# A change to a kernel

A Trainium2 kernel in raw Bass. Each change is traced through the code before it is run; then its result is given, and at the end why.

## The inputs

From the reference program:

~~~python
D_MODEL = 1024
BATCH = 1
SEQ = 256
DEPTH = 2
N_A = DEPTH // 2
N_B = DEPTH - N_A
POOL_WINDOWS = (2, 4, 8, 16)
POOL_GROUP = D_MODEL // len(POOL_WINDOWS)
N_HEADS = 16
HEAD_DIM = 64
N_KV_GROUPS = 4
HEADS_PER_GROUP = N_HEADS // N_KV_GROUPS
CMP_STRIDE = 16
CMP_LEN = 2 * CMP_STRIDE
CMP_HIDDEN = 128
SLC_BLOCK = 64
N_SELECT = 16
WINDOW = 512
Q_BLOCK = 64
N_BRANCH = 3
ROPE_THETA = 500000.0
ROT_DIM = HEAD_DIM // 4
D_FF = 2816
CONV_W = 3
PLE_DIM = 256
EPS = 1e-6
NEG = -1e30
FORCE_SCORE = 1e4
GRID_W = 64
CTX_LEN = 256
N_MOD = 6
SSD_HEADS = 16
SSD_HEAD_DIM = 64
SSD_INNER = SSD_HEADS * SSD_HEAD_DIM
SSD_GROUPS = 4
SSD_STATE = 128
SSD_CONV = 5
SSD_CHUNK = 128
SSD_BC = SSD_GROUPS * SSD_STATE
SSD_CONV_DIM = SSD_INNER + 2 * SSD_BC
SSD_STATE_COLS = SSD_CONV_DIM + 2 * SSD_HEADS
CF_CH = 1024
CF_KERNEL = 31
AB_IN = SSD_INNER + SSD_STATE_COLS + 2 * CF_CH
AB_OUT = SSD_INNER + CF_CH
HG_HEADS = 8
HG_DK = 128
HG_DV = D_MODEL // HG_HEADS
HG_KEY = HG_HEADS * HG_DK
def setup_inputs(seed=0):
    out = dict(first_inputs(seed))
    for name, value in second_inputs(seed + 1).items():
        if name != "x":
            out[name + "_2"] = value
    return out
def setup_inputs(seed=0):
    import zlib
    import numpy as np
    out = dict(_drawn_inputs(seed))
    spreads = {}
    factors = {'cmp_pos_k': 4.206,
     'cf_dw_b_2': 3.074,
     'cf_ln_b_2': 3.688,
     'hg_lb_2': 19.452,
     'norm_kv': 2.987,
     'ssd_conv_b_2': 3.086}
    for name, (base, spread) in spreads.items():
        noise = np.random.default_rng([zlib.crc32(name.encode()), seed]).standard_normal(out[name].shape)
        drawn = base * np.exp(spread * noise) if base else spread * noise
        out[name] = jnp.asarray(drawn.astype(out[name].dtype))
    for name, factor in factors.items():
        out[name] = (out[name] * factor).astype(out[name].dtype)
    return out
~~~

## The kernel

This version passes the check below. Parts that the changes do not touch are left out, as marked.

~~~python
from contextlib import ExitStack, contextmanager
import numpy as np
import concourse.bass as bass
from concourse import mybir
F32 = mybir.dt.float32
F32R = mybir.dt.float32r
BF16 = mybir.dt.bfloat16
I32 = mybir.dt.int32
U32 = mybir.dt.uint32
ALU = mybir.AluOpType
ACT = mybir.ActivationFunctionType
AX = mybir.AxisListType
# ... lines 13 to 15 left out
T = 256
# ... lines 17 to 19 left out
RING = 12
TILES = 8
WINDOWS = (2, 4, 8, 16)
MAXWIN = max(WINDOWS)
HEADS, HD, GROUPS = 16, 64, 4
HPG = HEADS // GROUPS
PAIRED_HEADS = [(2 * j + half) * HPG + r for j in range(GROUPS // 2) for r in range(HPG) for half in range(2)]
ROT = HD // 4
CMP_STRIDE, CMP_LEN = 16, 32
NCMP = T // CMP_STRIDE - 1
# ... lines 30 to 36 stand in the diff
    yield sems
    nc.clear_and_free_semaphores(sems)
    nc.all_engine_barrier(sem_only=True)
class Kit:
    def __init__(self, nc, ctx, weights, n_slots):
        self.nc, self.ctx = nc, ctx
        self.weights, self.n_slots = weights, n_slots
        self.next_slot = 0
        self.ring = self.sb("ring", [P, RING, TILES, P])
        self.ps = ctx.enter_context(nc.psum_tensor("ps", [P, 8, 512], F32))
        self.landed = [ctx.enter_context(nc.semaphore(f"slot_landed{i}")) for i in range(RING)]
# ... lines 48 to 50 left out
        first = self.next_slot
        self.next_slot += n
        return first
    def prefill(self, sp):
        for n in range(RING):
            sp.dma_start(self.ring[:, n], self.weights[n]).then_inc(self.landed[n], 16)
    def refill(self, sp, first, count, used, per=1, mult=1, base=0):
        count = max(0, min(count, self.n_slots - RING - first))
        rounds = count // RING
        def one(s, i):
            n = first + s
            at = n % RING
            sp.wait_ge(used, i * (RING // per * mult) + base + (s // per + 1) * mult)
            sp.dma_start(self.ring[:, at], self.weights[n + RING + i * RING]).then_inc(self.landed[at], 16)
        if rounds > 1:
            with sp.Fori(0, rounds) as i:
                for s in range(RING):
                    one(s, i)
        else:
            rounds = 0
        for s in range(rounds * RING, count):
            one(s, 0)
    def slot(self, pe, n, i=0):
# ... lines 74 to 89 stand in the diff
    squared, summed, rooted, _ = sems
    for t in range(KD):
        act.activation(k.sq[:, t, 0:n], x[:, t, :], ACT.Square).then_inc(squared, 1)
    act.wait_ge(summed, 1)
    act.activation(k.root[:, 0:n], k.ps[:, NORM_BANK, 0:n], ACT.Sqrt, scale=1.0 / D, bias=k.eps[:, 0:1]).then_inc(rooted, 1)
def norm_tensor(k, pe, sems, n):
    squared, summed, _, _ = sems
    for t in range(KD):
        pe.wait_ge(squared, t + 1)
        mm = pe.matmul(k.ps[:, NORM_BANK, 0:n], k.ones[:, :], k.sq[:, t, 0:n], start=(t == 0), stop=(t == KD - 1))
    mm.then_inc(summed, 1)
def norm_vector(k, dve, sems, x, h, gain, n):
    _, _, rooted, normed = sems
    dve.wait_ge(rooted, 1)
    dve.reciprocal(k.rstd[:, 0:n], k.root[:, 0:n])
# ... lines 105 to 108 left out
def constants(k, loads):
# ... lines 110 to 114 left out
    k.root = k.sb("root", [P, T2])
# ... lines 116 to 132 left out
def pool_mixer(k, x, gain, scale, rcount_in):
    nc = k.nc
    first = k.take(2)
    with ExitStack() as local:
# ... lines 137 to 141 left out
        with stage_semaphores(nc, "pool", *NORM_SEMS, "loaded", "u_ready", "mixed") as sems, \
# ... lines 143 to 152 left out
            def _(dve):
# ... lines 154 to 159 left out
                for gi, w in enumerate(WINDOWS):
# ... lines 161 to 167 left out
                    dve.tensor_tensor(u[:, t0:t0 + gt, :], u[:, t0:t0 + gt, :], hp[:, t0:t0 + gt, MAXWIN:],
                                      ALU.subtract).then_inc(u_ready, 1)
# ... lines 170 to 188 left out
    (w_hi, w_lo), (x_hi, x_lo) = w, x
    pe.matmul(out, w_hi, x_hi, start=start, stop=False)
    pe.matmul(out, w_hi, x_lo, start=False, stop=False)
    return pe.matmul(out, w_lo, x_hi, start=False, stop=stop)
def conv_ffn(k, x, gain, taps, name):
    nc = k.nc
    DOWN_PAIRS = KF // 2
    first = k.take(2 * (KF + DOWN_PAIRS))
    YB = 2
    WB = 2
    with ExitStack() as local:
        def sb(nm, shape, dtype=F32):
            return local.enter_context(nc.sbuf_tensor(f"{name}_{nm}", shape, dtype))
        h_hi = sb("h_hi", [P, KD, T], F32R)
        h_lo = sb("h_lo", [P, KD, T], F32R)
        hid = sb("hid", [P, 2, KF, T], F32R)
        y = k.h[:, 0:2 * YB, T:T2].rearrange("p (b h) t -> p b h t", h=2)
        w_hi = sb("w_hi", [P, WB, 2, TILES, P], F32R)
        w_lo = sb("w_lo", [P, WB, 2, TILES, P], F32R)
        with stage_semaphores(nc, name, *NORM_SEMS, "rounded", "h_split", "used", "w_rounded", "w_split", "based", "conved", "gated",
                              "made", "hid_rounded", "hidden", "summed_down") as sems, \
                nc.Block(name=name, no_gpsimd_drain=True) as block:
            norm, (rounded, h_split, used, w_rounded, w_split, based, conved, gated, made, hid_rounded, hidden, down_done) \
                = sems[:4], sems[4:]
            @block.sync
            def _(sp):
                k.refill(sp, first, 2 * (KF + DOWN_PAIRS), w_split, per=2)
            def matmul(pe, out, q, half, t, xt, start, stop):
                w = (w_hi[:, q % WB, half, t, :], w_lo[:, q % WB, half, t, :])
                return product_of_parts(pe, out, w, xt, start, stop)
            @block.tensor
            def _(pe):
# ... lines 221 to 235 stand in the diff
                    for half in range(2):
                        c = 2 * q + half
                        pe.wait_ge(hidden, c + 1 + YB)
                        for m in range(KD):
                            mm = matmul(pe, k.ps[:, m, 0:T], q + KF, half, m, (hid[:, 0, c, :], hid[:, 1, c, :]),
                                        c == 0, c == KF - 1)
                            if c == KF - 1:
                                mm.then_inc(down_done, 1)
                    if q < DOWN_PAIRS - 1:
# ... lines 245 to 310 stand in the diff
def ple(k, x, gain, p_in, name):
    nc = k.nc
    KP = PLE // P
    proj_slots, gate_slots = k.take(2), k.take(KD)
    with ExitStack() as local:
        pt = local.enter_context(nc.sbuf_tensor(f"{name}_p", [P, KP, T], F32))
        proj = local.enter_context(nc.sbuf_tensor(f"{name}_proj", [P, KD, T], F32))
        gate = local.enter_context(nc.sbuf_tensor(f"{name}_gate", [P, 2, T], F32))
        with stage_semaphores(nc, name, *NORM_SEMS, "loaded", "projected", "kept", "product", "gated", "applied") as sems, \
                nc.Block(name=name, no_gpsimd_drain=True) as block:
            norm, (loaded, projected, kept, product, gated, applied) = sems[:4], sems[4:]
# ... lines 322 to 327 left out
            def _(pe):
                pe.wait_ge(loaded, 16)
                for m in range(KD):
                    w = k.slot(pe, proj_slots + m // 4)
# ... lines 332 to 337 left out
                for m in range(KD):
                    if m >= 2:
                        pe.wait_ge(gated, m - 1)
# ... lines 341 to 345 left out
            def _(act):
                norm_scalar(k, act, norm, x, T)
                act.wait_ge(projected, KD)
                for m in range(KD):
                    act.activation(proj[:, m, :], k.ps[:, m // 2, m % 2 * T:(m % 2 + 1) * T], ACT.Copy).then_inc(kept, 1)
                for m in range(KD):
# ... lines 352 to 354 left out
                    act.activation(gate[:, m % 2, :], k.ps[:, 4 + m % 2, 0:T], ACT.Sigmoid).then_inc(gated, 1)
            @block.vector
            def _(dve):
                norm_vector(k, dve, norm, x, k.h[:, :, 0:T], gain, T)
                for m in range(KD):
                    dve.wait_ge(gated, m + 1)
                    dve.wait_ge(kept, m + 1)
# ... lines 362 to 364 left out
def nsa(k, x, gain_kv, gain_q, pos, rope, gate_w_in, cmp_w1_in, cmp_small_in, masks_in, modulated):
    nc = k.nc
    first, o_slots = k.take(20), k.take(KD * (1 + MOD_PER))
# ... lines 368 to 372 left out
    with local:
# ... lines 374 to 377 left out
        with ExitStack() as tmp:
# ... lines 379 to 414 left out
            with stage_semaphores(nc, "nsa", *NORM_SEMS, "loaded", "w1_loaded", "cleared", "q_normed", "used", "angled", "sined",
# ... lines 416 to 620 left out
                def _(act):
# ... lines 622 to 648 left out
                    def exps(m):
# ... lines 650 to 655 left out
                        for qt, to, bank, nk in ((0, s0, S0, P), (1, s1, S1, T)):
                            act.wait_ge(topped, 2 * m + qt + 1)
                            for half in range(2):
                                for br in range(2):
                                    ex = act.activation(to[:, at, half, br, :], k.ps[:, bank + half, br * nk:(br + 1) * nk], ACT.Exp,
                                                        bias=top[:, qt, half, br:br + 1], accum_out=total[:, qt, half, 1 + br:2 + br])
# ... lines 662 to 815 left out
def linear_residual(k, name, first, inp, n, x, x_cols, modulated):
    nc = k.nc
    cond, bias, mods, weights, gains = modulated
# ... lines 819 to 893 left out
def first_block_arrays(a):
# ... lines 895 to 900 left out
    for i in range(2):
# ... lines 902 to 904 left out
        taps = np.concatenate([a["ffn_conv"][i], a["ffn_conv_b"][i][None]], 0)
# ... lines 906 to 946 left out
TT = T2 // P
SH, SP_, SG, SN = 16, 64, 4, 128
SREP = SH // SG
XBC = (SH * SP_ + 2 * SG * SN) // P
XS_TILES = SH * SP_ // P
SCONV, CFK = 5, 31
GRID = 64
ROWS = T // GRID
GH, GC = 8, 64
# ... lines 956 to 959 left out
KE = DEXP // P
# ... lines 961 to 985 left out
        mm = pe.matmul(k.ps[j * MOD_CG:(j + 1) * MOD_CG, bank, :], padded[:, t, :], of[:, at % D:at % D + MOD_RUN],
                       start=(t == 0), stop=(t == KD - 1))
# ... lines 988 to 990 left out
        mm = pe.transpose(k.ps[:, bank, q * P:(q + 1) * P], rows[:, q * P:(q + 1) * P], k.ident[:, :])
    return mm
def mod_keep(k, dve, n, bank, bias, mods, weights, gains):
    layer, third = divmod(n, MOD_BANKS)
    for q in range(MOD_RUN // P):
# ... lines 996 to 998 left out
        last = dve.tensor_tensor(mods[:, layer, tiles, :], of, b, ALU.add)
    for which, scale in ((0, 1), (1, 4)):
        if scale // 2 == third:
# ... lines 1002 to 1005 left out
            last = dve.tensor_tensor(o, o, weights[which][:, layer * KD:(layer + 1) * KD].unsqueeze(2).broadcast_to([P, KD, 2]),
# ... lines 1007 to 1016 left out
def mod_norm_shift(k, act, segs, shift, made, ready, col_major=False):
# ... lines 1018 to 1040 left out
def mod_norm_high(k, act, shift, made, h_hi, rounded, by_column=False):
    for t in range(KD):
        for j in range(SEGS):
            act.wait_ge(made, t * SEGS + j + 1)
            act.activation(segment(h_hi, t, j, by_column), token_order(k, t, j, by_column), ACT.Identity,
                           bias=shift[:, t, j:j + 1]).then_inc(rounded, 1)
def mod_norm_split(k, dve, norm, x, gain, shift, made, rounded, h_hi, h_lo, h_split, by_column=False):
# ... lines 1048 to 1050 left out
    for t in range(KD + 1):
# ... lines 1052 to 1056 left out
        if t:
            for j in range(SEGS):
                dve.wait_ge(rounded, (t - 1) * SEGS + j + 1)
                last = dve.scalar_tensor_tensor(segment(h_lo, t - 1, j, by_column), token_order(k, t - 1, j, by_column),
                                                shift[:, t - 1, j:j + 1], segment(h_hi, t - 1, j, by_column), ALU.add, ALU.subtract)
            last.then_inc(h_split, 1)
def even_in(k, x, col, gain, shift, zs, xbc, dt, cond, padded, mod_bias, mods, weights, gains):
# ... lines 1064 to 1072 left out
    HALF = TILES // 2
# ... lines 1074 to 1078 left out
    with ExitStack() as local:
        def sb(name, shape, dtype=F32):
            return local.enter_context(nc.sbuf_tensor(f"even_{name}", shape, dtype))
        WB = 3
        h_hi = sb("h_hi", [P, KD, T2], F32R)
        h_lo = sb("h_lo", [P, KD, T2], F32R)
        w_hi = sb("w_hi", [P, WB, HALF, P], F32R)
        w_lo = sb("w_lo", [P, WB, HALF, P], F32R)
        raw = sb("dt_raw", [P, 2, TT * 32])
        scaled = (k.root, k.rstd)
        with stage_semaphores(nc, "even_in", *NORM_SEMS, "made", "rounded", "h_split", "used", "w_rounded", "w_split",
# ... lines 1090 to 1101 left out
            def whole(step, after):
# ... lines 1103 to 1162 left out
            def _(act):
                def split(g):
                    if g < 2 * NM:
                        n, half = divmod(g, 2)
                        act.wait_ge(used, g + 1)
                        act.copy(w_hi[:, g % WB].rearrange("p a f -> p (a f)"),
                                 k.slot(act, at_slot[n])[:, half * HALF:(half + 1) * HALF, :].rearrange("p a f -> p (a f)")
                                 ).then_inc(w_rounded, 1)
# ... lines 1171 to 1179 left out
                def scale_taps(n):
                    take_rows(n)
                    at, upto = [max(0, len(shared) * (i - FROM) // (NM - FROM)) for i in (n, n + 1)]
                    for i in range(at, upto):
# ... lines 1184 to 1190 left out
                        if j == CFK // 2:
                            sc = act.activation(cf[:, m, :], u[:, m, :], ACT.Identity, scale=ftaps[:, m, j:j + 1],
                                                bias=ftaps[:, m, CFK:CFK + 1])
# ... lines 1194 to 1222 left out
                for m in range(XBC):
# ... lines 1224 to 1226 left out
                    act.activation(xbc[:, m, :], k.ps[:, n % BANKS, :], ACT.Identity, scale=ctaps[:, m, SCONV // 2:SCONV // 2 + 1],
                                   bias=ctaps[:, m, SCONV:SCONV + 1]).then_inc(based, 1)
# ... lines 1229 to 1253 left out
            def _(dve):
                def split(g):
                    if g < 2 * NM:
                        n, half = divmod(g, 2)
                        dve.wait_ge(w_rounded, g + 1)
                        dve.tensor_tensor(w_lo[:, g % WB], k.ring[:, at_slot[n] % RING, half * HALF:(half + 1) * HALF, :],
                                          w_hi[:, g % WB], ALU.subtract).then_inc(w_split, 1)
# ... lines 1261 to 1294 left out
                def step_logs():
                    dve.wait_ge(dt_product, 1)
                    bias = col("dt_bias").unsqueeze(1).broadcast_to([P, TT, 32])
# ... lines 1298 to 1320 left out
                steps = 8 + XBC
                for n in range(steps):
# ... lines 1323 to 1326 left out
                    else:
                        m, bank = n - 8, (16 + n) % BANKS
                        for j in (0, 1, 3, 4):
                            s = j - SCONV // 2
                            lo, hi = max(0, -s), max(0, s)
                            last = dve.scalar_tensor_tensor(
# ... lines 1333 to 1340 left out
def ssd(k, col, tri, dt, zs, xbc):
# ... lines 1342 to 1348 left out
    with ExitStack() as local:
# ... lines 1350 to 1363 left out
        with stage_semaphores(nc, "ssd_prep", "a_ready", "la_ready", "cleared", "turned", "kept", "summed", "across", "rounded",
                              "ended") as sems, nc.Block(name="ssd_prep", no_gpsimd_drain=True) as block:
            a_ready, la_ready, cleared, turned, kept, summed, across, rounded, ended = sems
# ... lines 1367 to 1450 left out
        with stage_semaphores(nc, "ssd", "rows", "expd", "mixed", "summed", "added", "xdt_made", "xw_made", "faded") as sems, \
# ... lines 1452 to 1456 left out
            def _(pe):
# ... lines 1458 to 1473 left out
                def back(u):
# ... lines 1475 to 1502 left out
            def _(act):
                for u, (s, d, c, g) in enumerate(units):
# ... lines 1505 to 1507 left out
                    for h in range(SREP):
                        ex = act.activation(seg[:, u % 2, h, :], k.ps[:, u % 2, h * P:(h + 1) * P], ACT.Exp,
                                            bias=nacum[:, c, d, g * SREP + h:g * SREP + h + 1])
# ... lines 1511 to 1535 left out
            def _(dve):
                def spread(i):
                    s, d, c, _ = units[i * SG]
                    if i >= 2:
                        dve.wait_ge(summed, (i - 1) * SG)
                    dve.tensor_tensor(heads(xdt[:, i % 2, :]), heads(xs_tok[:, c, :]),
                                      dt4[:, c, d, :].unsqueeze(2).broadcast_to([P, SH, SP_]), ALU.mult).then_inc(xdt_made, 1)
# ... lines 1543 to 1550 left out
                def back(u):
# ... lines 1552 to 1579 left out
def even_out(k, x, col, zs, cf, gate):
    nc = k.nc
    first = k.take(2 * KD)
    gain, ln_g, ln_b = col("ssd_norm_g"), col("ln_g"), col("ln_b")
    part, c_root = zs[:, 0:2, :], zs[:, 2, :]
    HALF, WB, BANKS, NS = TILES // 2, 3, 4, 2 * KD
    Z_BANK, MEAN_BANK, C_BANK = 7, 6, 5
    with ExitStack() as local:
# ... lines 1588 to 1591 left out
        w_hi = sb("w_hi", [P, WB, HALF, P], F32R)
        w_lo = sb("w_lo", [P, WB, HALF, P], F32R)
        with stage_semaphores(nc, "even_out", "w_rounded", "w_split", "used", "z_squared", "z_rounded", "z_split", "z_summed",
# ... lines 1595 to 1640 left out
                def split(g):
                    if g < 2 * NS:
                        n, half = divmod(g, 2)
                        if g >= WB:
                            act.wait_ge(used, g - WB + 1)
                        act.copy(w_hi[:, g % WB].rearrange("p a f -> p (a f)"),
                                 k.slot(act, first + n)[:, half * HALF:(half + 1) * HALF, :].rearrange("p a f -> p (a f)")
                                 ).then_inc(w_rounded, 1)
# ... lines 1649 to 1677 left out
            def _(dve):
                def split(g):
                    if g < 2 * NS:
                        n, half = divmod(g, 2)
                        dve.wait_ge(w_rounded, g + 1)
                        dve.tensor_tensor(w_lo[:, g % WB], k.ring[:, (first + n) % RING, half * HALF:(half + 1) * HALF, :],
                                          w_hi[:, g % WB], ALU.subtract).then_inc(w_split, 1)
# ... lines 1685 to 1687 left out
                def take_product(n):
# ... lines 1689 to 1695 left out
                    for s in range(SEGS):
                        xs = x[:, m, s * T:(s + 1) * T]
                        last = dve.scalar_tensor_tensor(xs, of[:, s * T:(s + 1) * T], gate[:, m, s:s + 1], xs, ALU.mult, ALU.add)
# ... lines 1699 to 1739 left out
    first = k.take(EXPERTS * RING)
# ... lines 1741 to 1770 left out
        with stage_semaphores(nc, f"{name}_route", *NORM_SEMS, "made", "ready", "routed", "scored", "picked", "placed",
                              "turned", "kept", "rows_stored") as sems, nc.Block(name=f"{name}_route", no_gpsimd_drain=True) as block:
# ... lines 1773 to 1879 left out
def moe_experts(k, name, tt_n, first, comb, place, chosen, pick, share, slot_number, tok_number, rows_hbm, y_hbm):
    nc = k.nc
    GU = KD
    with ExitStack() as local:
        def sb(nm, shape, dtype=F32):
            return local.enter_context(nc.sbuf_tensor(f"{name}_{nm}", shape, dtype))
        WB = 4
        w_hi = sb("w_hi", [P, WB, 2, 512], F32R)
        w_lo = sb("w_lo", [P, WB, 2, 512], F32R)
# ... lines 1889 to 1894 left out
        hid = sb("hid", [P, 512])
# ... lines 1896 to 1900 left out
        with stage_semaphores(nc, f"{name}_experts", "tok_made", "selected", "idx_summed", "idx_made", "got_even", "got_odd",
# ... lines 1902 to 1951 left out
            def _(pe):
# ... lines 1953 to 1964 left out
                def slot(e, j, own_parts, bank, is_first, is_last):
                    pe.wait_ge(w_split, step(e, j) + 1)
                    for half in range(2):
                        out = k.ps[:, bank + half, :]
                        wh, wl = w_hi[:, j % WB, half, :], w_lo[:, j % WB, half, :]
                        mm = product_of_parts(pe, out, own_parts, (wh, wl), is_first, is_last)
                    mm.then_inc(used, 1)
# ... lines 1972 to 2013 left out
                def split(e, *steps):
                    for j in steps:
                        act.wait_ge(used, step(e, j) + 1)
                        act.copy(w_hi[:, j % WB].rearrange("p h f -> p (h f)"),
                                 k.slot(act, first + GU + j, e).rearrange("p a f -> p (a f)")).then_inc(w_rounded, 1)
# ... lines 2019 to 2068 left out
                def split(e, *steps):
                    for j in steps:
                        dve.wait_ge(w_rounded, step(e, j) + 1)
                        dve.tensor_tensor(w_lo[:, j % WB].rearrange("p h f -> p (h f)"),
                                          k.ring[:, (first + GU + j) % RING].rearrange("p a f -> p (a f)"),
                                          w_hi[:, j % WB].rearrange("p h f -> p (h f)"), ALU.subtract).then_inc(w_split, 1)
# ... lines 2075 to 2194 left out
def moe_late(k, x, segs, gate, name, n, tt_n, first, late, fullest):
    nc = k.nc
    with ExitStack() as local:
# ... lines 2198 to 2201 left out
        hid = sb("hid", [P, KE, n])
        act_g = sb("act_g", [P, 2, n])
        with stage_semaphores(nc, name, "read", "spread", "diag_made", "product", "gated", "hidden", "down", "added"
                              ) as sems, nc.Block(name=name, no_gpsimd_drain=True) as block:
            read, spread, diag_made, product, gated, hidden, down, added = sems
# ... lines 2207 to 2276 left out
def odd_mixer(k, x, col, gain, shift, gate, hmask, reset):
# ... lines 2278 to 2280 left out
    with outer:
# ... lines 2282 to 2287 left out
        with ExitStack() as local:
# ... lines 2289 to 2291 left out
            NS, F0, G0, O0 = 48, 8, 32, 40
# ... lines 2293 to 2298 left out
            h_hi = tb("hg_h_hi", [P, KD, T2], F32R)
            h_lo = tb("hg_h_lo", [P, KD, T2], F32R)
            w_hi = tb("hg_w_hi", [P, WB, TILES, P], F32R)
            w_lo = tb("hg_w_lo", [P, WB, TILES, P], F32R)
            lb = tb("hg_lbs", [P, 3, GH])
# ... lines 2304 to 2312 left out
            LATE = GH - 2
# ... lines 2314 to 2318 left out
            with stage_semaphores(nc, "odd", *NORM_SEMS, "made", "rounded", "h_split", "used", "w_rounded", "w_split",
                                  "lb1", "lb2", "lb3", "v_made", "v_kept", "taken", "logged", "kx_made", "cum", "expd", "rels",
                                  "turned", "turn_kept", "atts", "att_kept", "states", "chained", "mixed", "kept",
                                  "unit_made", "o_squared", "o_summed", "o_rooted", "o_inverted", "o_spread", "o_normed", "o_rounded", "o_split") as sems, \
                    nc.Block(name="odd", no_gpsimd_drain=True) as block:
                norm, (made, rounded, h_split, used, w_rounded, w_split, lb1, lb2, lb3, v_made, v_kept, taken, logged, kx_made,
                       cum, expd, rels, turned, turn_kept, atts, att_kept, states, chained, mixed, kept,
                       unit_made, o_squared, o_summed, o_rooted, o_inverted, o_spread, o_normed, o_rounded, o_split) = sems[:4], sems[4:]
# ... lines 2327 to 2342 left out
                def _(pool):
                    pool.memset(unit[:, :], 0.0)
                    pool.drain()
                    pool.memset(unit[:, GH - 1:GH], 1.0).then_inc(unit_made, 1)
                @block.tensor
                def _(pe):
# ... lines 2349 to 2362 left out
                    def project(n):
                        pe.wait_ge(w_split, n + 1)
                        if n - F0 < len(PR):
                            pe.wait_ge(v_kept, n - F0 + 1)
                        else:
                            pe.wait_ge(taken, n - F0 - len(PR) + 1)
# ... lines 2369 to 2404 left out
                    def mix(h):
                        pe.wait_ge(att_kept, 2 * h + 2)
                        pe.wait_ge(chained, 2 * h + 2)
                        if h:
                            pe.wait_ge(kept, h)
# ... lines 2410 to 2419 left out
                    def sum_squares(part, first, last):
                        pe.wait_ge(o_squared, part + 1)
                        n = last - first
                        for h in range(first, last):
                            r = h - first
                            mm = pe.matmul(k.ps[0:n, OUT, T:T2], unit[:, GH - 1 - r:GH - 1 - r + n], osq[:, h, :],
                                           start=(r == 0), stop=(r == n - 1))
                        mm.then_inc(o_summed, 1)
                    def spread(h, first, last, part):
                        n = last - first
                        pe.wait_ge(o_inverted, part + 1)
                        at = h % 2 * T
                        pe.matmul(k.ps[:, FACTOR[h], at:at + T], k.ident[0:n, h - first:h - first + 1].broadcast_to([n, P]),
                                  logs[0:n, part, 0:T], start=True, stop=True).then_inc(o_spread, 1)
                    def out_part(m, heads):
                        n = O0 + m
                        pe.wait_ge(w_split, n + 1)
                        for t in heads:
                            pe.wait_ge(o_split, t + 1)
                            mm = product_of_parts(pe, k.ps[:, m, 0:T], (w_hi[:, n % WB, t, :], w_lo[:, n % WB, t, :]),
                                                  (o_hi[:, t, :], o_lo[:, t, :]), t == 0, t == GH - 1)
                        return mm
                    for h in range(ROUNDS):
                        places = tiles(h)
                        if live(h - 3):
                            mix(h - 3)
                        if live(h - 2):
                            turn_ends(h - 2, 0)
# ... lines 2448 to 2457 stand in the diff
                        for n in places[1]:
                            project(n)
                        if live(h - 2):
# ... lines 2461 to 2472 stand in the diff
                    pe.wait_ge(taken, G0 - F0 + GH)
                    for m in range(WB):
                        out_part(m, range(LATE))
                    for t in range(LATE, GH):
                        spread(t, LATE, GH, 1)
                    for m in range(WB):
                        out_part(m, range(LATE, GH)).then_inc(used, 1)
                    for m in range(WB, KD):
                        out_part(m, range(GH)).then_inc(used, 1)
                @block.scalar
                def _(act):
                    def split(n):
                        if n < NS:
                            act.wait_ge(used, n + 1)
                            act.copy(w_hi[:, n % WB], k.slot(act, in_slots + n)).then_inc(w_rounded, 1)
# ... lines 2488 to 2491 left out
                    mod_norm_high(k, act, shift, made, h_hi, rounded, by_column=True)
                    act.wait_ge(lb1, 1)
                    act.activation(lb[:, 0:2, :], lb[:, 0:2, :], ACT.Exp).then_inc(lb2, 1)
                    for n in range(F0):
                        split(n + WB)
                    act.wait_ge(h_split, KD)
                    for i in range(8):
                        if i < 7:
                            act.wait_ge(v_made, i + 1)
                        else:
                            act.wait_ge(used, F0 + WB)
                        act.copy(v[:, i // 2, i % 2 * 512:(i % 2 + 1) * 512], k.ps[:, i, :]).then_inc(v_kept, 1)
# ... lines 2504 to 2507 left out
                    def exps(h, d):
# ... lines 2509 to 2516 left out
                        act.activation(rel[:, d, KM:KB + 1, :], rin[:, d, 1:3, :], ACT.Exp, scale=-1.0).then_inc(expd, 1)
                    def root(part, n):
                        act.wait_ge(o_summed, part + 1)
                        act.activation(logs[0:n, part, 0:T], k.ps[0:n, OUT, T:T2], ACT.Sqrt, scale=1.0 / P, bias=k.eps[0:n, 0:1]
                                       ).then_inc(o_rooted, 1)
                    def take(n):
                        act.wait_ge(used, n + 1 + WB)
                        of = k.ps[:, PR[(n - F0) % 3], :]
                        if n >= G0:
                            act.activation(sg[:, n - G0, :], of[:, 0:T], ACT.Silu).then_inc(taken, 1)
                            return
                        h, d = (n - F0) // 3, (n - F0) % 3 - 1
                        if d < 0:
                            act.activation(q[:, h, :], of[:, 0:T], ACT.Silu).then_inc(taken, 1)
# ... lines 2531 to 2533 left out
                        act.activation(kx[:, h % 2, d, :], of, ACT.Sigmoid).then_inc(taken, 1)
                    def logs_of(h):
                        act.drain()
                        for d in range(2):
                            if h:
                                act.wait_ge(cum, 2 * h + d - 1)
                            act.activation(logs[:, d, :], kx[:, h % 2, d, :], ACT.Ln, scale=lb[:, 1, h:h + 1], bias=lb[:, 0, h:h + 1]
                                           ).then_inc(logged, 1)
                        act.drain()
                        for d in range(2):
                            act.activation(kx[:, h % 2, d, :], kx[:, h % 2, d, :], ACT.Identity, scale=lb[:, 2, h:h + 1],
                                           bias=lb[:, 1, h:h + 1]).then_inc(kx_made, 1)
                    for h in range(ROUNDS):
                        places = tiles(h)
                        if live(h - 3):
                            act.wait_ge(mixed, h - 2)
                            if h - 3 == GH - 1:
                                act.activation(osq[:, h - 3, :], k.ps[:, OUT, 0:T], ACT.Square).then_inc(o_squared, 1)
                            act.activation(o[:, h - 3, :], k.ps[:, OUT, 0:T], ACT.Copy).then_inc(kept, 1)
                        if live(h - 2):
                            keep_turned(h - 2, 0)
                        if h == GH + 1:
                            act.wait_ge(rels, 2 * GH)
                            act.activation(osq[:, 0:LATE, :], o[:, 0:LATE, :], ACT.Square).then_inc(o_squared, 1)
                        if live(h - 1):
                            exps(h - 1, 0)
                        for n in places[0]:
                            split(n + WB)
                        if live(h - 2):
# ... lines 2563 to 2575 stand in the diff
                        if live(h):
# ... lines 2577 to 2587 stand in the diff
                @block.vector
                def _(dve):
                    def split(n):
                        if n < NS:
                            dve.wait_ge(w_rounded, n + 1)
                            dve.tensor_tensor(w_lo[:, n % WB], k.ring[:, (in_slots + n) % RING], w_hi[:, n % WB], ALU.subtract
                                              ).then_inc(w_split, 1)
                    dve.tensor_tensor(lb[:, 2, :], lb_in[:, 0:GH], lb_in[:, GH:], ALU.max)
                    dve.drain()
                    for i in range(2):
                        lw = dve.tensor_tensor(lb[:, i, :], lb_in[:, i * GH:(i + 1) * GH], lb[:, 2, :], ALU.subtract)
# ... lines 2599 to 2601 left out
                    mod_norm_split(k, dve, norm, x, gain, shift, made, rounded, h_hi, h_lo, h_split, by_column=True)
# ... lines 2603 to 2605 left out
                    dve.tensor_tensor(lb[:, 2, :], lb[:, 0, :], lb[:, 1, :], ALU.add)
                    dve.drain()
                    dve.reciprocal(lb[:, 2, :], lb[:, 2, :])
                    dve.drain()
                    dve.tensor_tensor(lb[:, 0, :], lb[:, 1, :], lb[:, 2, :], ALU.mult)
                    dve.drain()
                    dve.tensor_scalar(lb[:, 1, :], lb[:, 0, :], -1.0, 1.0, ALU.mult, ALU.add)
                    dve.drain()
                    dve.tensor_scalar(lb[:, 2, :], lb[:, 1, :], -1.0, None, ALU.mult).then_inc(lb3, 1)
# ... lines 2615 to 2677 left out
                    def invert(part, n):
                        dve.wait_ge(o_rooted, part + 1)
                        dve.reciprocal(logs[0:n, part, 0:T], logs[0:n, part, 0:T]).then_inc(o_inverted, 1)
                    def gate_out(first, last):
                        dve.wait_ge(taken, G0 - F0 + last)
                        dve.wait_ge(o_squared, 1 + first // LATE)
                        dve.wait_ge(kept, last)
                        dve.tensor_tensor(o[:, first:last, :], o[:, first:last, :], sg[:, first:last, :], ALU.mult)
# ... lines 2686 to 2690 left out
                    def split_out(t):
                        dve.wait_ge(o_rounded, t + 1)
                        dve.tensor_tensor(o_lo[:, t, :], o[:, t, :], o_hi[:, t, :], ALU.subtract).then_inc(o_split, 1)
                    for h in range(ROUNDS):
# ... lines 2695 to 2702 left out
                            split(n + WB)
                        if live(h - 1):
                            weigh(h - 1, 0)
                        for n in places[1]:
                            split(n + WB)
                        if live(h - 2):
                            mask(h - 2, 1)
                            chain(h - 2, 1)
# ... lines 2711 to 2719 stand in the diff
                        norm_out(t)
                        if t:
                            split_out(t - 1)
                    gate_out(LATE, GH)
                    invert(1, GH - LATE)
                    dve.drain()
                    for t in range(4, LATE):
                        norm_out(t)
                        split_out(t - 1)
                    split_out(LATE - 1)
                    for t in range(LATE, GH):
                        norm_out(t)
                    for t in range(LATE, GH):
# ... lines 2733 to 2773 left out
def second_block_cols(a, cl, at):
# ... lines 2775 to 2777 left out
    def spread(row):
        return np.broadcast_to(np.asarray(row).reshape(1, -1), (P, np.asarray(row).size))
# ... lines 2780 to 2785 left out
    taps = np.concatenate([a["ssd_conv_w_2"][0], a["ssd_conv_b_2"]], 0)
    put("ssd_taps", taps.reshape(SCONV + 1, XBC, P).transpose(2, 1, 0).reshape(P, -1))
    taps = np.concatenate([a["cf_dw_w_2"][0], a["cf_dw_b_2"]], 0)
# ... lines 2789 to 2803 left out
    half = i // (GC // 2)
# ... lines 2805 to 2810 left out
def second_block(k, x, col, tri, hmask, reset, slot_number, tok_number, modulated, stop=None):
    hbm = (k.nc.dram_tensor("token_rows", [T2, D], F32).ap(), k.nc.dram_tensor("expert_rows", [EXPERTS * P, D], F32).ap())
    k.upto = tri[:, 0, :]
    cond, bias, mods, weights, gains = modulated
# ... lines 2815 to 2833 left out
def build_program(nc, ins, out, n_slots, col_at):
    with ExitStack() as ctx:
        k = Kit(nc, ctx, ins["weights"], n_slots)
        stored = ctx.enter_context(nc.semaphore("stored"))
        both = k.sb("both", [P, KD, T2])
# ... lines 2839 to 2850 left out
        def taps(i):
# ... lines 2852 to 2873 left out
    first, parts, at = first_block_arrays(a)
# ... lines 2875 to 2898 left out
~~~

## The check

Each version is built for the chip and then run in the instruction-level simulator with its race detector on. The run must end, and the outputs must be finite and agree with the reference within bounds. A version can fail by a data race, a semaphore race, a deadlock, NaN or inf, wrong values, a read of memory that it has not written, or a refusal by the build. The simulator fills memory that was never written with NaN and refuses most reads of bytes that still belong to an earlier tile. The race detector takes semaphore waits and drains, with what follows from them, as order. Queue order serves between TensorE's matmuls and transposes, except in the row-tile case below; on another engine it does not order a compute instruction's write after an earlier compute instruction's read, whatever the distance. It also counts as data races, when nothing orders them, two engines on one PSUM bank and 32-partition quadrant, reads included; two matmuls from different row tiles of one tiling mode into one bank and quadrant; and two Pool instructions in which different Q7 cores both read or both write the same 16 partitions, the cores being counted from each operand's start partition. A wait on an engine's compute instruction covers its earlier compute instructions. Most reads of SBUF or PSUM bytes last written under another tensor's name are refused, padding included.

## Change 1, to the kernel above

~~~diff
--- before.py
+++ after.py
@@ -30,7 +30,6 @@
 DFF = 2816
 KF = DFF // P
 PLE = 256
-PAIRS_PER_ROUND = RING // 2
 @contextmanager
 def stage_semaphores(nc, stage, *names):
     sems = [nc.alloc_semaphore(f"{stage}_{n}") for n in names]
@@ -74,16 +73,6 @@
         at = n % RING
         pe.wait_ge(self.landed[at], 16 * (n // RING + 1) + i * 16)
         return self.ring[:, at]
-def rounds_then_rest(engine, steps, per_round, body):
-    whole = steps // per_round
-    if whole > 1:
-        with engine.Fori(0, whole) as i:
-            for j in range(per_round):
-                body(i * per_round + j, j, i)
-    else:
-        whole = 0
-    for n in range(whole * per_round, steps):
-        body(n, n, 0)
 NORM_SEMS = ("squared", "summed", "rooted", "normed")
 NORM_BANK = 7
 def norm_scalar(k, act, sems, x, n):
@@ -221,15 +210,16 @@
                 pe.sem_inc(used, WB)
                 norm_tensor(k, pe, norm, T)
                 pe.wait_ge(h_split, KD)
-                def pair(p, j, i):
+                def pair(p):
                     pe.wait_ge(conved, p + 1)
                     pe.wait_ge(w_split, p + 1)
                     for half in range(2):
                         for t in range(KD):
-                            mm = matmul(pe, k.ps[:, j % 2, half * T:(half + 1) * T], j, half, t, (h_hi[:, t, :], h_lo[:, t, :]),
+                            mm = matmul(pe, k.ps[:, p % 2, half * T:(half + 1) * T], p, half, t, (h_hi[:, t, :], h_lo[:, t, :]),
                                         t == 0, t == KD - 1)
                     mm.then_inc(used, 1)
-                rounds_then_rest(pe, KF, PAIRS_PER_ROUND, pair)
+                for p in range(KF):
+                    pair(p)
                 pe.wait_ge(conved, KF + YB)
                 for q in range(DOWN_PAIRS):
                     pe.wait_ge(w_split, KF + q + 1)
@@ -245,66 +235,68 @@
                         mm.then_inc(used, 1)
             @block.scalar
             def _(act):
-                def split(q, j, i, ring_rounds):
+                def split(q):
                     act.wait_ge(used, q + 1)
                     for half in range(2):
-                        w = k.slot(act, first + 2 * j + half, ring_rounds)
-                        act.copy(w_hi[:, j % WB, half], w).then_inc(w_rounded, 1)
-                split(0, 0, 0, 0)
+                        w = k.slot(act, first + 2 * q + half)
+                        act.copy(w_hi[:, q % WB, half], w).then_inc(w_rounded, 1)
+                split(0)
                 norm_scalar(k, act, norm, x, T)
-                split(1, 1, 0, 0)
+                split(1)
                 for t in range(KD):
                     act.wait_ge(norm[3], t + 1)
                     act.copy(h_hi[:, t, :], k.h[:, t, 0:T]).then_inc(rounded, 1)
-                def pair(p, j, i):
+                def pair(p):
                     act.wait_ge(used, p + 1 + WB)
                     act.wait_ge(hidden, p + 1)
                     for half in range(2):
-                        act.activation(y[:, j % YB, half], k.ps[:, j % 2, half * T:(half + 1) * T], ACT.Identity,
-                                       scale=taps[:, bass.ds(p + half * KF, 1), 2], bias=taps[:, bass.ds(p + half * KF, 1), 3]
+                        act.activation(y[:, p % YB, half], k.ps[:, p % 2, half * T:(half + 1) * T], ACT.Identity,
+                                       scale=taps[:, slice(p + half * KF, p + half * KF + 1), 2], bias=taps[:, slice(p + half * KF, p + half * KF + 1), 3]
                                        ).then_inc(based, 1)
-                    split(p + WB, j + WB, i, i)
+                    split(p + WB)
                     act.wait_ge(conved, p + 1 + YB)
-                    act.activation(y[:, j % YB, 1], y[:, j % YB, 1], ACT.Silu).then_inc(gated, 1)
+                    act.activation(y[:, p % YB, 1], y[:, p % YB, 1], ACT.Silu).then_inc(gated, 1)
                     act.wait_ge(made, p + 1)
-                    act.copy(hid[:, 0, p], y[:, j % YB, 0]).then_inc(hid_rounded, 1)
-                rounds_then_rest(act, KF, PAIRS_PER_ROUND, pair)
+                    act.copy(hid[:, 0, p], y[:, p % YB, 0]).then_inc(hid_rounded, 1)
+                for p in range(KF):
+                    pair(p)
                 for q in range(KF + WB, KF + DOWN_PAIRS):
-                    split(q, q, 0, 0)
+                    split(q)
             @block.vector
             def _(dve):
-                def split(q, j, i, ring_rounds):
+                def split(q):
                     for half in range(2):
                         dve.wait_ge(w_rounded, 2 * q + half + 1)
-                        tt = dve.tensor_tensor(w_lo[:, j % WB, half], k.ring[:, (first + 2 * j + half) % RING], w_hi[:, j % WB, half],
+                        tt = dve.tensor_tensor(w_lo[:, q % WB, half], k.ring[:, (first + 2 * q + half) % RING], w_hi[:, q % WB, half],
                                                ALU.subtract)
                     tt.then_inc(w_split, 1)
-                split(0, 0, 0, 0)
+                split(0)
                 norm_vector(k, dve, norm, x, k.h[:, :, 0:T], gain, T)
                 dve.sem_inc(conved, YB)
                 dve.sem_inc(hidden, YB)
                 for t in range(KD):
                     dve.wait_ge(rounded, t + 1)
                     dve.tensor_tensor(h_lo[:, t, :], k.h[:, t, 0:T], h_hi[:, t, :], ALU.subtract).then_inc(h_split, 1)
-                split(1, 1, 0, 0)
-                def pair(p, j, i):
+                split(1)
+                def pair(p):
                     dve.wait_ge(based, 2 * p + 2)
                     for back in (1, 2):
                         for half in range(2):
                             st = dve.scalar_tensor_tensor(
-                                y[:, j % YB, half, back:], k.ps[:, j % 2, half * T:(half + 1) * T - back],
-                                taps[:, bass.ds(p + half * KF, 1), 2 - back], y[:, j % YB, half, back:], ALU.mult, ALU.add)
+                                y[:, p % YB, half, back:], k.ps[:, p % 2, half * T:(half + 1) * T - back],
+                                taps[:, slice(p + half * KF, p + half * KF + 1), 2 - back], y[:, p % YB, half, back:], ALU.mult, ALU.add)
                         if back == 1:
                             dve.drain()
                     st.then_inc(conved, 1)
-                    split(p + WB, j + WB, i, i)
+                    split(p + WB)
                     dve.wait_ge(gated, p + 1)
-                    dve.tensor_tensor(y[:, j % YB, 0], y[:, j % YB, 0], y[:, j % YB, 1], ALU.mult).then_inc(made, 1)
+                    dve.tensor_tensor(y[:, p % YB, 0], y[:, p % YB, 0], y[:, p % YB, 1], ALU.mult).then_inc(made, 1)
                     dve.wait_ge(hid_rounded, p + 1)
-                    dve.tensor_tensor(hid[:, 1, p], y[:, j % YB, 0], hid[:, 0, p], ALU.subtract).then_inc(hidden, 1)
-                rounds_then_rest(dve, KF, PAIRS_PER_ROUND, pair)
+                    dve.tensor_tensor(hid[:, 1, p], y[:, p % YB, 0], hid[:, 0, p], ALU.subtract).then_inc(hidden, 1)
+                for p in range(KF):
+                    pair(p)
                 for q in range(KF + WB, KF + DOWN_PAIRS):
-                    split(q, q, 0, 0)
+                    split(q)
                 for m in range(KD):
                     dve.wait_ge(down_done, m + 1)
                     dve.tensor_tensor(x[:, m, :], k.ps[:, m, 0:T], x[:, m, :], ALU.add)
@@ -2448,10 +2440,6 @@
                             attend(h - 2, 0)
                         for n in places[0]:
                             project(n)
-                        if h == GH + 1:
-                            pe.wait_ge(unit_made, 1)
-                            pe.wait_ge(kept, LATE + 1)
-                            sum_squares(0, 0, LATE)
                         if live(h - 2):
                             carry(h - 2, 0)
                             turn_ends(h - 2, 1)
@@ -2461,12 +2449,13 @@
                             attend(h - 2, 1)
                             carry(h - 2, 1)
                         if h == GH + 1:
-                            pe.wait_ge(taken, G0 - F0 + GH - 2)
-                            for t in range(4):
-                                spread(t, 0, LATE, 0)
+                            pe.wait_ge(unit_made, 1)
+                            pe.wait_ge(kept, LATE + 1)
+                            sum_squares(0, 0, LATE)
                         for n in places[2]:
                             project(n)
-                    for t in range(4, LATE):
+                    pe.wait_ge(taken, G0 - F0 + GH - 2)
+                    for t in range(LATE):
                         spread(t, 0, LATE, 0)
                     pe.wait_ge(kept, GH)
                     sum_squares(1, LATE, GH)
@@ -2563,13 +2552,13 @@
                             keep_turned(h - 2, 1)
                         if live(h - 1):
                             exps(h - 1, 1)
-                        if h == GH + 1:
-                            root(0, LATE)
                         for n in places[0]:
                             take(n)
                         for n in places[1]:
                             split(n + WB)
                             take(n)
+                        if h == GH + 1:
+                            root(0, LATE)
                         for n in places[2]:
                             take(n)
                             split(n + WB)
@@ -2577,11 +2566,13 @@
                             logs_of(h)
                         if h == GH + 1:
                             act.activation(osq[:, LATE, :], o[:, LATE, :], ACT.Square)
+                            act.activation(lb[:, 0, :], lb[:, 1, :], ACT.Sqrt)
                     def round_out(t):
                         act.wait_ge(o_normed, t + 1)
                         act.copy(o_hi[:, t, :], o[:, t, :]).then_inc(o_rounded, 1)
+                    round_out(0)
                     root(1, GH - LATE)
-                    for t in range(GH):
+                    for t in range(1, GH):
                         round_out(t)
                     for n in range(O0 + WB, NS):
                         split(n)
@@ -2711,9 +2702,8 @@
                         if live(h - 1):
                             weigh(h - 1, 1)
                         if h == GH + 1:
+                            gate_out(0, LATE)
                             invert(0, LATE)
-                            gate_out(0, LATE)
-                            dve.drain()
                         for n in places[2]:
                             split(n + WB)
                     for t in range(4):
~~~

### Trace

**Step 1. The hunks in order.**
- `PAIRS_PER_ROUND` and `rounds_then_rest` go.
- conv_ffn on PE, ACT and DVE: `Fori` over pairs becomes a Python loop. It touches banks `p % 2`, `w_hi/w_lo[q % WB]`, `y[p % YB]`, the taps, the ring slots, and `used`, `w_rounded`, `w_split`, `based`, `conved`, `gated`, `made`, `hidden`.
- odd PE: `sum_squares(0, 0, LATE)` moves from after places[0] to after places[1]. The spreads 0..3, with their `taken` wait, move from round GH+1 to behind the loop.
- odd ACT: `root(0, LATE)` moves behind the places[1] takes. A Sqrt from `lb[:, 1, :]` into `lb[:, 0, :]` is added, and `round_out(0)` now precedes `root(1, ...)`.
- odd DVE: `gate_out(0, LATE)` now precedes `invert(0, LATE)`, and the drain goes.

**Step 2. Are the unrolled indices equal?** KF = 22 and a round was 6 pairs, or 12 slots = RING. For p = 0, j = 0. For p = 13, the old i = 2 and j = 1 gave slot `first + 2 + half` with a wait raised by 32. The new slot `first + 26 + half` has the same residue mod 12 and `n // RING` two larger, so the wait is the same. For p = 21 the old i = 3, j = 3 gives bank 1, and 21 % 2 = 1. WB and YB are 2 and 6 is even, so the buffers agree. The old last splits used q directly, and split(23) at p = 21 had j = 5, i = 3, the same ring place. The slice of width one replaces `bass.ds(..., 1)` with the same [P, 1] shape. The waits use the same p expressions. The refill on sync keeps its own `Fori` and `w_split` counts. This part is equivalent.

**Step 3. Does moving the sum deadlock?** GH = 8 and LATE = 6, so this is round 9. PE waits `kept >= 7`; ACT posts the seventh `kept` at the head of round 9, for `h - 3 = 6`. It also waits `o_squared >= 1`, posted after that on ACT. ACT then runs the places[0] and places[1] takes, which need only PE projections issued before the sum. `root(0)` waits `o_summed >= 1` after them. No cycle is seen.

**Step 4. Do DVE's new order and lost drain hold?** `gate_out(0, 6)` waits `taken >= 24 + 6 = 30`, `o_squared >= 1` and `kept >= 6`. The old PE waited for `taken >= 30` before projecting places[2], so the 30th take (tile 37) stands in places[1] of round 9 or earlier, ahead of root. Then `invert(0)` posts `o_inverted`. `norm_out(0)` reads the `o` that the gate wrote. The Trainium skill says a DVE read after write needs a semaphore or the like. `spread` waits `o_inverted >= 1`, whose reciprocal is issued after the gate multiply, and a wait on an engine's compute instruction covers its earlier compute instructions. If `norm_out` waits `o_spread`, the gate is covered. Its body is left out, but it consumes the spread factor, so such a wait is required anyway.

**Step 5. Is the added Sqrt safe?** `lb[:, 1, :]` was made as 1 minus a normalised exponential and is not negative, so no NaN arises. The target `lb[:, 0, :]` was last read as the bias of Ln in `logs_of(7)`. The `act.drain()` in the middle of `logs_of` stands after those reads, so the write is ordered. Later Identity scalings read planes 1 and 2 only. No printed line reads plane 0 afterwards. The operand is SBUF to SBUF on ACT and legal.

**Step 6. Does round_out(0) before root(1) block?** It waits `o_normed >= 1`. DVE's `norm_out(0)` stands ahead of `gate_out(LATE, GH)` and `invert(1, ...)`. PE's spreads 0..5 stand ahead of `sum_squares(1, ...)`. Nothing in that chain needs the second root.

**Step 7. Who now separates root(0) from the next writer of bank OUT?** `root(0)` reads `k.ps[0:6, OUT, T:T2]`, bank OUT, quadrant 0. In round 10 PE runs `mix(7)`, since `live(h - 3)` holds. Its product goes to `k.ps[:, OUT, 0:T]`, as ACT's read after `mixed` shows. The columns differ, but bank and quadrant are shared. The Trainium skill's PSUM page says that a TensorE write and a ScalarE read on one bank and quadrant collide even at disjoint columns.

In the old order PE ran `spread(0..3)` in round 9, each waiting `o_inverted >= 1`. That increment follows `o_rooted`, hence root's read, so the old mix(7) was ordered after it. The new order has no spread until after the loop.

**Step 8. Do other waits before mix(7) imply root(0)?**
- `att_kept >= 16`: it concerns head 7's attention, attended in round 9 before the sum. The DVE `mask(7, 1)` stands ahead of gate and invert. The incrementing line is not printed, but the producers named stand before root.
- `chained >= 16`: `chain(7, 1)` on DVE, also before `invert(0)`.
- `kept >= 7`: posted at the head of round 9 on ACT, before root.
- Projections between the sum and mix(7): only tile 39 can remain. `project(39)` waits `taken >= 29`. That take is tile 36, before root by step 4.
- Its `w_split` wait, 40, rests on a split issued WB tiles earlier, also before root.
So PE can issue mix(7) while ACT is still waiting for or executing root(0). Queue order on PE gives only sum before mix, and nothing printed makes PE wait for ACT's read.

Part of mix's body is left out. A wait on `o_rooted` there would close this, but no printed line has one and the old order did not need it.

**Step 9. Remaining places.** Delayed spreads 0..3 use FACTOR banks that the old code filled before the round 9 places[2] projections and read after the loop, so those banks are not the one tile 39 uses. `taken >= 30` still precedes them. The second sum waits `kept >= GH`, and by then the spreads order root(0) before it.

**Step 10. Weighing.** The conv_ffn rewrite, the DVE reorder and the Sqrt come out clean. What remains is the lost order from ACT's `root(0)` read to PE's `mix(7)` write in bank OUT. The forecast is a PSUM bank data race, with doubt left by the hidden lines of mix.

Verdict before the run: it fails with a data race (chance of passing: 30 in 100).

### Result

The version failed with a data race.

~~~text
PsumBankConflict: PSUM bank conflict (core 0): PE WRITE(ps) and the earlier Activation READ(ps) both use PSUM bank 7, partitions 0-31, and nothing orders them: the earlier instruction is Activation instruction #1635 and engine PE is only synchronized with Activation instructions through #1633.
Prior Instruction I-19366 : ACT Activation wait:S[odd_o_summed]>=1 out=[dt.float32@hg_logs_set:[[1024, 6], [1, 256]]] in=[dt.float32@ps_set+3840:[[4096, 6], [1, 256]], dt.float32@eps_set:[[1, 6], [1, 1]], 0.0078125, 0] func=ActivationFunctionType.Sqrt  update:S[odd_o_rooted]++1
Current Instruction I-18580 :  PE Matmult wait:S[odd_kept]>=7 out=[dt.float32@ps_set+3584:[[4096, 128], [1, 128]]] in=[dt.float32@hg_att_set:[[512, 128], [1, 128]], dt.float32@sq_set+2944:[[4096, 128], [1, 128]]] start_tensor_calc=True stop_tensor_calc=False tile_size=(128, 128) tile_position=(0, 0) 
~~~

## Trying a fix

Step 7 found it: the ACT Sqrt that waits `odd_o_summed` >= 1 is `root(0, LATE)`, and the PE Matmult that waits `odd_kept` >= 7 is `mix(7)`; both use bank 7, partitions 0-31. PE knows ACT only through #1633; the read is #1635. `mix(7)` needs a wait on `o_rooted`.

~~~diff
--- before.py
+++ after.py
@@ -2398,4 +2398,6 @@
                         pe.wait_ge(att_kept, 2 * h + 2)
                         pe.wait_ge(chained, 2 * h + 2)
+                        if h == GH - 1:
+                            pe.wait_ge(o_rooted, 1)
                         if h:
                             pe.wait_ge(kept, h)
~~~

Only the two roots post `o_rooted`, so count 1 proves that the first read is over before `mix(7)`. ACT reaches that root after work PE issued earlier, hence no cycle; the second root needs a sum issued after `mix(7)`, hence no semaphore race. The remaining risk is in the left-out `norm_out`: with the spreads delayed, its reads of a factor bank must wait for both spreads of a pair. The paired last heads suggest that they do. Chance of passing: 85 in 100.

The patched version passed the check.

The run confirms that the wait on `o_rooted` closes the conflict without a deadlock; the patched version was not run on a chip. The patch cures the fault and gives up only the overlap of `mix(7)` with the first root. The forecast guessed at the left-out `norm_out`: the pass shows no race there in this order, but not which waits it holds. No run tested the other hunks alone.

## Why change 1 failed

The deciding rule is the check's rule on one PSUM bank and 32-partition quadrant, and the Trainium skill's PSUM page agrees. Before the change the waits of `spread(0..3)` on `o_inverted`, which follows `o_rooted`, kept PE behind root's read. By that page a chip would be harmed whenever the two accesses overlap in time, with an error status and mostly wrong read data (not run on a chip).

The trace in hindsight. The trace's forecast was right, and steps 7 and 8 decided it.

Step 2 is false in "For p = 21 the old i = 3, j = 3" and "split(23) at p = 21 had j = 5, i = 3". Here 22 // 6 = 3 whole rounds cover p = 0 to 17, and the rest ran `body(n, n, 0)`. So p = 21 had i = 0, j = 21, and `split(23)` had j = 23, i = 0. Its example for p = 13 is false too: pair 13 called `split(15, 3, 2, 2)`, which used slot `first + 6 + half` with the wait raised by 32, and the new slot is `first + 30 + half`; `split(13)` was called at p = 11 with j = 7, i = 1. The equivalence still holds, since 30 - 6 is two rings.

The failing run settles the doubt about a hidden `o_rooted` wait in `mix`: none orders the first matmul. Step 4 rested on the unseen body of `norm_out`, step 8 on unprinted `mask` and `chain` bodies, and step 9 on the unprinted `FACTOR`. The patched version passed with all of these as they were.

To carry over. When an instruction with a wait is moved later, list what that wait also ordered on its engine: here, check that the next matmul into a PSUM bank still follows the other engine's last read of that bank and quadrant, even at other columns.
